# A change to a kernel

A Trainium2 kernel in raw Bass. Each change is traced through the code before it is run; then its result is given, and at the end why.

## The inputs

From the reference program:

~~~python
D_MODEL = 1024
BATCH = 1
SEQ = 256
DEPTH = 2
A_HEADS = 16
A_KV_HEADS = 4
A_HEAD_DIM = 64
A_REP = A_HEADS // A_KV_HEADS
IDX_HEADS = 8
IDX_DIM = 64
IDX_TOPK_MAX = 256
Q_BLOCK = 128
A_Q = A_HEADS * A_HEAD_DIM
A_KV = A_KV_HEADS * A_HEAD_DIM
A_IN = A_Q + 2 * A_KV + IDX_HEADS * IDX_DIM + IDX_DIM + IDX_HEADS
A_SPLITS = (A_Q, A_Q + A_KV, A_Q + 2 * A_KV, A_Q + 2 * A_KV + IDX_HEADS * IDX_DIM,
            A_Q + 2 * A_KV + IDX_HEADS * IDX_DIM + IDX_DIM)
B_HEADS = 4
B_DK = D_MODEL // 2 // B_HEADS
B_DV = D_MODEL // B_HEADS
B_GATE_RANK = 16
B_GATE_TAU = 16.0
B_CHUNK = 64
B_QK = B_HEADS * B_DK
B_V = B_HEADS * B_DV
B_IN = 2 * B_QK + 2 * B_V + B_GATE_RANK
B_SPLITS = (B_QK, 2 * B_QK, 2 * B_QK + B_V, 2 * B_QK + 2 * B_V)
D_FF = 4 * D_MODEL
ROPE_THETA = 500000.0
ROT_DIM = A_HEAD_DIM // 4
LN_EPS = 1e-5
RMS_EPS = 1e-6
DN_ALPHA = (2 * DEPTH) ** 0.25
DN_BETA = (8 * DEPTH) ** -0.25
N_A_LAYERS = (DEPTH + 1) // 2
N_B_LAYERS = DEPTH // 2
DEPTH_2 = 1
def setup_inputs(seed=0):
    out = dict(first_inputs(seed))
    for name, value in second_inputs(seed + 1).items():
        if name != "x":
            out[name + "_2"] = value
    return out
def setup_inputs(seed=0):
    import zlib
    import numpy as np
    out = dict(_drawn_inputs(seed))
    spreads = {}
    factors = {'b_b_a': 4.426,
     'b_g_norm': 8.0,
     'b_fgt_2': 32.856,
     'lam_q1_2': 4.431,
     'lam_k1_2': 3.186,
     'lam_k2_2': 2.822,
     'diff_norm_2': 2.768,
     'b_glu_2': 7.302,
     'conv_dw_b_2': 3.971,
     'conv_ln_g_2': 2.797,
     'conv_ln_b_2': 8.0,
     'b_gate_2': 8.0,
     'ffn_dw_b_2': 3.892}
    for name, (base, spread) in spreads.items():
        noise = np.random.default_rng([zlib.crc32(name.encode()), seed]).standard_normal(out[name].shape)
        drawn = base * np.exp(spread * noise) if base else spread * noise
        out[name] = __import__('jax').numpy.asarray(drawn.astype(out[name].dtype))
    for name, factor in factors.items():
        out[name] = (out[name] * factor).astype(out[name].dtype)
    return out
~~~

## The kernel

This version passes the check below. Parts that the changes do not touch are left out, as marked.

~~~python
import numpy as np
import concourse.bass as bass
from concourse import mybir
from concourse.alu_op_type import AluOpType as ALU
from contextlib import ExitStack
P = 128
S = 256
D = 1024
DB = D // P
RING = 4
UT = 16
UW = UT * P
# ... lines 13 to 30 left out
UNITS = [("iq", 2), ("k", 1), ("v", 1), ("q", 4), ("ao", 4),
         ("up00", 8), ("dn00", 8), ("up01", 8), ("dn01", 8),
         ("gq", 2), ("gk", 2), ("gv", 4), ("gr", 4), ("go", 4),
         ("up10", 8), ("dn10", 8), ("up11", 8), ("dn11", 8),
         ("aq", 2), ("ak", 2), ("av", 2), ("fq", 2), ("fk", 2), ("fv", 2),
         ("c", 4), ("s", 6), ("gate0", 4), ("br0", 2), ("gate3", 4), ("br3", 2),
         ("gate1", 4), ("br1", 2), ("gate2", 4), ("br2", 2), ("out", 4),
         ("xk", 2), ("xv", 2), ("xq", 2), ("xo", 2),
         ("fu", FB), ("fd", DB * FB // UT)]
COUNT = dict(UNITS)
U0 = {}
NU = 0
# ... lines 43 to 49 stand in the diff
    def add(name, i=0, unit=None, banks=1):
        job[name, i] = n[0]
        n[0] += banks
        if unit:
            last[U0[unit] + i] = n[0] - 1
    def units(name, count, banks=1):
        for i in range(count):
            add(name, i, name, banks)
# ... lines 58 to 64 left out
    add("ik"); units("iq", 2); add("iw"); add("rope", 0); add("rope", 1); add("rope", 2)
    units("k", 1)
    for i in range(4):
        add("idx", i)
    add("rope", 3); units("v", 1); add("idx", 4); add("idx", 5)
# ... lines 70 to 76 left out
    for layer in range(2):
        for half in range(2):
            units(f"up{layer}{half}", 8)
            if half == 0:
                units(f"dn{layer}0", 8)
        for i in range(8):
            if i == 4:
                add(f"ln{2 * layer + 1}_shift")
            add(f"dn{layer}1", i, f"dn{layer}1")
# ... lines 86 to 99 stand in the diff
    norm("pre_mix")
    units("aq", 2); add("fg")
    for name in ("ak", "av", "fq", "fk", "fv", "c", "s"):
        units(name, COUNT[name])
    add("gate0", 0, "gate0"); add("gate0", 1, "gate0"); add("ya_sq"); add("gate0", 2, "gate0"); add("ya_rstd", 0); add("ya_rstd", 1)
    add("gate0", 3, "gate0"); units("br0", 2, 2); units("gate3", 4); units("br3", 2, 2)
    add("gate1", 0, "gate1"); add("gate1", 1, "gate1"); add("conv_mean"); add("gate1", 2, "gate1"); add("conv_sq")
    add("gate1", 3, "gate1"); add("conv_rstd"); units("br1", 2, 2); units("gate2", 4); units("br2", 2, 2)
    add("out", 0, "out"); add("out", 1, "out"); add("mem_sq"); add("out", 2, "out"); add("mem_rstd"); add("out", 3, "out")
    add("xk", 0, "xk"); add("post_mix_sq"); add("xk", 1, "xk"); add("post_mix_rstd"); add("xv", 0, "xv"); add("pre_x_sq"); add("xv", 1, "xv"); add("pre_x_rstd"); units("xq", 2); units("xo", 2, 2)
    norm("post_x"); norm("pre_ffn")
    units("fu", FB)
# ... lines 112 to 117 left out
JOB, LAST = plan()
CONSTS = [("ident", P), ("ones", S), ("causal", S), ("chunk", S), ("perm", P), ("level", 7 * 64), ("scan", S),
          ("inv", 1), ("rot", 1), ("norot", 1), ("ln_eps", 1), ("rms_eps", 1), ("one", 1), ("zero", 1), ("neg", 8)]
# ... lines 121 to 124 left out
def shape_constants():
# ... lines 126 to 141 left out
    for l in range(6):
        half = 32 >> l
# ... lines 144 to 157 left out
def build(nc, units_d, x_d, mem_d, pos_d, vec_d, const_d, narrow_a_d, narrow_b_d, narrow_f_d, w_a2_d, b_fgt_d, lam_d, out_d):
# ... lines 159 to 162 left out
    with ctx:
        def sem(name):
            return ctx.enter_context(nc.semaphore(name))
        def sbuf(name, shape, dt=f32, where=ctx):
            return where.enter_context(nc.sbuf_tensor(name, shape, dt))
# ... lines 168 to 182 left out
        def const(name, a=0, b=None):
            n = dict(CONSTS)[name]
            return consts[:, CC[name] + a:CC[name] + (n if b is None else b)]
        def vcol(name, i=0):
            return vec[:, COL[name] + i:COL[name] + i + 1]
        ident, ones = const("ident"), const("ones", 0, P)
        lg = [sbuf(f"lg{i}", [P, 2, S]) for i in range(2)]
        pr = [sbuf(f"pr{i}", [P, 2, S]) for i in range(2)]
        pT = [sbuf(f"pT{i}", [P, 4, P]) for i in range(2)]
# ... lines 192 to 194 left out
        squares_of = pr + lg
        shsq = pT[0][0:1, 0:2, :].rearrange("p a s -> p (a s)")
# ... lines 197 to 207 left out
        scores, apT = lg + pr + [sc4, sc5], pT + [pT2, pT3]
        rbuf = [rbuf0, rbuf1]
        fh, fl, relu0, relu1, sqr0, sqr1 = stage(
            ("fh", [P, 16, S], f32r), ("fl", [P, 16, S], f32r), ("relu0", [P, 2, S]), ("relu1", [P, 2, S]),
            ("sqr0", [P, 2, S]), ("sqr1", [P, 2, S]))
        relu, sqr = [relu0, relu1], [sqr0, sqr1]
        narrow_b, w_a2, alow, gqT, gkT, gv_tok, rgate, gtmp, bcum, decay, qk, attnT, state1, state2 = stage(
# ... lines 215 to 222 stand in the diff
            ("fv_tok", [P, 2, 512]), ("upad", [P, 4, CPAD + S]), ("conv", [P, 4, S]), ("scpad", [P, 2, 2 + S]),
            ("sgate", [P, 4, S]), ("mtmp0", [P, 2, S]), ("mtmp1", [P, 2, S]), ("bhi", [P, 4, S], f32r),
            ("blo", [P, 4, S], f32r), ("lamv", [P, 4, 64]), ("lamt", [P, 8]), ("fgt", [8, S]), ("fc", [72, S]),
            ("bfg", [8, 1]))
        akT = gate[:, 0:4, :]
        av_tok = gate[:, 4:8, :].rearrange("p (t a) s -> p t (a s)", t=2)
# ... lines 229 to 235 left out
        lin = [ctx.enter_context(nc.psum_tensor(f"lin{i}", [P, 2, S], f32)) for i in range(RING)]
        att = [ctx.enter_context(nc.psum_tensor(f"att{i}", [P, 512], f32)) for i in range(4)]
        raw_full = [sem(f"raw_full{i}") for i in range(RING)]
        hi_ready = sem("hi_ready")
        lo_ready, pool_lo_ready = sem("lo_ready"), sem("pool_lo_ready")
        negated, added_lo = sem("negated"), [sem(f"added_lo{i}") for i in range(RING)]
        job_done = sem("job_done")
        evac = [sem(f"evac{i}") for i in range(RING)]
        x_loaded, consts_loaded, vec_loaded = sem("x_loaded"), sem("consts_loaded"), sem("vec_loaded")
        cols_loaded, iw_rows = sem("cols_loaded"), sem("iw_rows")
        pos_loaded, narrow_a_loaded, gla_loaded = sem("pos_loaded"), sem("narrow_a_loaded"), sem("gla_loaded")
        mix_loaded, mem_loaded, out_stored = sem("mix_loaded"), sem("mem_loaded"), sem("out_stored")
        split_hi, split_lo = sem("split_hi"), sem("split_lo")
        reduced, trig = sem("reduced"), sem("trig")
        roped, kswapped = sem("roped"), sem("kswapped")
        idx_acc = sem("idx_acc")
        lg_ready, neg_ready, exp_done, p_ready = sem("lg_ready"), sem("neg_ready"), sem("exp_done"), sem("p_ready")
        pT_psum, pT_sb, pv_psum, o_done = sem("pT_psum"), sem("pT_sb"), sem("pv_psum"), sem("o_done")
        a_exp, a_inv, a_scaled = sem("a_exp"), sem("a_inv"), sem("a_scaled")
        a_pT_psum, a_pT_sb = sem("a_pT_psum"), [sem("a_pT_even"), sem("a_pT_odd")]
        a_pv_psum, a_done = sem("a_pv_psum"), sem("a_done")
        z_summed, centered, squared, normed = sem("z_summed"), sem("centered"), sem("squared"), sem("normed")
        shifted, near_squared, near_added, shift_squared = sem("shifted"), sem("near_squared"), sem("near_added"), sem("shift_squared")
        paired, scaled, inv_ready = sem("paired"), sem("scaled"), sem("inv_ready")
        sqr_done, fhi, flo = sem("sqr_done"), sem("fhi"), sem("flo")
        softplus = sem("softplus")
# ... lines 262 to 267 stand in the diff
        mixed, conv_done, conv_normed, conv_tanh = sem("mixed"), sem("conv_done"), sem("conv_normed"), sem("conv_tanh")
        ff_tap, ff_conv, ff_tanh, ff_y, ff_hi, ff_lo = sem("ff_tap"), sem("ff_conv"), sem("ff_tanh"), sem("ff_y"), sem("ff_hi"), sem("ff_lo")
        dve_step, act_step = sem("dve_step"), sem("act_step")
        def counts(events):
            n, out = 0, {}
            for name, k in events:
# ... lines 274 to 300 left out
        def evacuated(eng, j, g=None):
            eng.wait_ge(evac[j % RING], per(j // RING + 1, g, 1))
        def filled(eng, j, g=None):
            eng.wait_ge(job_done, per(j + 1, g, RING))
        class Chain:
            def __init__(self, eng, s):
                self.eng, self.sem, self.n, self.g, self.step = eng, s, 0, None, 0
            def link(self, ins):
                ins.then_inc(self.sem, 1)
                self.n += 1
                self.eng.wait_ge(self.sem, per(self.n, self.g, self.step))
            def note(self, ins):
                ins.then_inc(self.sem, 1)
                self.n += 1
                return self.n
# ... lines 316 to 320 left out
        UNITS_ATT = [("D", j, t) for j in range(4) for t in range(2)] \
# ... lines 322 to 334 left out
        def att_scores(u, m):
            bank, at = (m, 0) if UNITS_ATT[u][0] == "D" else (u % 2, S * m)
# ... lines 337 to 365 left out
        def _(pool):
            def low_part(u):
                pool.wait_ge(hi_ready, u + 1)
                nc.gpsimd.tensor_tensor(wlo[u % RING][:], raw[u % RING][:], whi[u % RING][:].bitcast(f32), ALU.subtract).then_inc(pool_lo_ready, 1)
# ... lines 370 to 384 left out
        def _(pe):
            mm = nc.tensor.matmul
            def bank(j, g=None):
                if j >= RING:
                    evacuated(pe, j - RING, g)
                return lin[j % RING]
# ... lines 391 to 398 left out
            def unit_up(u, j, g=None):
                arrived(u, g)
                o = bank(j, g)
                for m in range(2):
                    for k in range(DB):
                        last = three(o[:, m, :], tile(u, m * DB + k), (xh[:, k, :], xl[:, k, :]), k == 0, k == DB - 1)
                last.then_inc(job_done, 1)
# ... lines 406 to 455 left out
            def unit_tok(u, j):
                arrived(u)
                o = bank(j)
                for t in range(2):
                    for k in range(DB):
                        at = slice(t * P, (t + 1) * P)
                        last = three(o[:, t, :], (xh[:, k, at], xl[:, k, at]), tile(u, 2 * k, 2), k == 0, k == DB - 1)
                last.then_inc(job_done, 1)
# ... lines 464 to 479 left out
            def keep_warm(n):
                for _ in range(n):
                    mm(att[0][:, 0:P], ident, ident, start=True, stop=True)
# ... lines 483 to 600 left out
            def pair_scores(p):
# ... lines 602 to 604 left out
                for m in range(2):
                    w, q = P * (m + 1), slice(m * P, m * P + P)
                    for e in range(2):
# ... lines 608 to 610 left out
                        if m:
                            last.then_inc(job_done, 1)
# ... lines 613 to 642 left out
            last.then_inc(job_done, 1)
# ... lines 644 to 649 left out
            last.then_inc(job_done, 1)
            def rope(r, raw_jobs, src):
# ... lines 652 to 655 left out
                mm(o[:, 0:n, :], const("perm"), src, start=True, stop=True).then_inc(job_done, 1)
# ... lines 657 to 661 left out
            for i in range(6):
# ... lines 663 to 671 left out
                last.then_inc(job_done, 1)
# ... lines 673 to 711 left out
            ups("gq", "gla")
            ups("gk")
            pe.wait_ge(gla_loaded, 32)
            pe.wait_ge(normed, NORMED["ln1"] + 4)
            o = bank(JOB["alow", 0])
            for k in range(DB):
                last = mm(o[0:16, 0, :], narrow_b[:, k, :], h[:, k, :], start=k == 0, stop=k == DB - 1)
            last.then_inc(job_done, 1)
            evacuated(pe, JOB["alow", 0])
            for i in range(2):
                o = bank(JOB["gate_a", i])
                for n in range(2):
# ... lines 724 to 731 stand in the diff
                o = bank(JOB["level", l])[:].rearrange("p a (b s) -> p (a b) s", s=64)
                for hd in range(4):
                    for c in range(4):
                        at = slice(c * 64, c * 64 + 64)
                        both = qk[:, 4 * (l % 2) + hd, at]
# ... lines 737 to 786 stand in the diff
                pe.wait_ge(gla_squared, hd + 1)
                for b in range(2):
                    last = token_sum(o, 2 * hd, z[:, 2 * hd + b, :], hd == b == 0, hd == 3 and b == 1, 64)
            last.then_inc(job_done, 1)
            keep_warm(3)
            for i in range(2):
                spread("gla", i, 2)
            keep_warm(9)
# ... lines 795 to 800 left out
            o = bank(JOB["fg", 0])
            for k in range(DB):
                last = mm(o[0:8, 0, :], narrow_f[:, k, :], z[:, k, :], start=k == 0, stop=k == DB - 1)
            last.then_inc(job_done, 1)
# ... lines 805 to 822 left out
            for i in range(1, 4):
                unit_up(U0["gate0"] + i, JOB["gate0", i])
                att_step(10 + i, ATT0["D"], 16)
                if i == 1:
# ... lines 827 to 830 left out
                    last.then_inc(job_done, 1)
# ... lines 832 to 846 left out
            for i in range(4):
                unit_up(U0["gate1"] + i, JOB["gate1", i])
                if i == 1:
# ... lines 850 to 853 left out
                    last.then_inc(job_done, 1)
# ... lines 855 to 924 left out
        def _(act):
            f = nc.scalar.activation
            chain = Chain(act, act_step)
            eps_ln, eps_rms, one = const("ln_eps"), const("rms_eps"), const("one")
            def two(t, c):
                return t[:, 2 * c:2 * c + 2, :]
# ... lines 931 to 1029 left out
            f(iwT[64:72, :], lin[j % RING][64:72, 0, :], ACT.Copy).then_inc(iw_rows, 1)
            for r in (0, 64):
                last = f(ikT[r:r + 64, 0, :], lin[j % RING][0:64, 0, :], ACT.Copy)
            last.then_inc(evac[j % RING], 1)
# ... lines 1034 to 1042 left out
            f(iw[:], lin[j % RING][:, :, 0:8], ACT.Copy, scale=8 ** -0.5).then_inc(evac[j % RING], 1)
            copy("k", 0, kT[:])
            for i in range(6):
# ... lines 1046 to 1051 left out
                f(rbuf[i % 2][:], lin[j % RING][:].rearrange("p a s -> p (a s)"), ACT.Relu, scale=64 ** -0.5).then_inc(evac[j % RING], 1)
            act.wait_ge(roped, 4)
            f(kswap[0:64, :, :], kT[64:128, :, :], ACT.Copy).then_inc(kswapped, 1)
            f(kswap[64:128, :, :], kT[0:64, :, :], ACT.Copy).then_inc(kswapped, 1)
# ... lines 1056 to 1066 left out
            def pair_transposed(p):
# ... lines 1068 to 1070 left out
                f(apT[2 * (p % 2)][:, 0:3, :], att[0][:, 0:3 * P].rearrange("p (n q) -> p n q", q=P), ACT.Copy).then_inc(a_pT_sb[0], 1)
            def pair_result(p):
                act.wait_ge(a_pv_psum, p + 1)
                f(qT[:, p, :], att[2 + p % 2][:, 0:S], ACT.Copy).then_inc(a_done, 1)
# ... lines 1075 to 1095 left out
            def mlp(layer):
                for half in range(2):
                    up, dn = f"up{layer}{half}", f"dn{layer}{half}"
                    base = 8 * (2 * layer + half)
                    with act.Fori(0, 2) as g:
                        for i in range(RING):
# ... lines 1102 to 1104 left out
                            f(relu[i % 2][:], lin[j % RING][:], ACT.Relu).then_inc(evac[j % RING], 1)
                            act.wait_ge(sqr_done, per(base + i + 1, g, RING))
                            f(fh[:, bass.ds(g * 8 + 2 * i, 2), :], sqr[i % 2][:], ACT.Copy).then_inc(fhi, 1)
# ... lines 1108 to 1125 left out
            for i in range(2):
                copy("gq", i, two(gqT, i), 128 ** -0.5)
            for i in range(2):
                copy("gk", i, two(gkT, i))
            j = JOB["alow", 0]
            filled(act, j)
# ... lines 1132 to 1140 stand in the diff
            def level_decay(l):
                act.wait_ge(lvl_arg, l + 1)
                f(decay[:], gtmp[:], ACT.Exp, scale=1.0 / 16).then_inc(lvl_exp, 1)
# ... lines 1144 to 1175 stand in the diff
            split("go", qk, lambda c: evacuated(act, JOB["gla_rstd", c // 2]) if c % 2 else act.wait_ge(gla_y, c // 2 + 1))
            narrow_units("go", "ln2")
            layer_norm("ln2", "mlp1", lambda m: vcol("ln_mix_b", DB + m))
            mlp(1)
            squares("pre_mix", z, is_scaled("ln3"), 4, lambda m: vcol("ln_mlp_b", DB + m))
            deviation("pre_mix", D, eps_rms)
# ... lines 1182 to 1188 left out
            chain.link(f(fc[0:8, :], fgt[:], ACT.Abs))
            chain.link(f(fc[0:8, :], fc[0:8, :], ACT.Exp, scale=-1.0))
            f(fc[0:8, :], fc[0:8, :], ACT.Ln, bias=one[0:8, :]).then_inc(fg_soft, 1)
            act.wait_ge(lam_dot, 2)
            f(lamt[:, 2:4], lamt[:, 0:2], ACT.Exp).then_inc(lam_exp, 1)
# ... lines 1194 to 1202 left out
            def branch_split(n, src, ready):
                for c in range(2):
                    ready(c)
                    f(two(bhi, c), two(src, c), ACT.Copy).then_inc(b_hi, 1)
            def gates(b, i):
# ... lines 1208 to 1212 left out
                last.then_inc(evac[j % RING], 1)
            for s in range(10):
                if s < 4:
                    unit("c", s)
                    j = JOB["c", s]
                    if s % 2 == 0:
# ... lines 1219 to 1222 left out
                        last.then_inc(evac[j % RING], 1)
                else:
# ... lines 1225 to 1227 left out
                    if i % 3 == 0:
                        if i:
                            evacuated(act, JOB["s", i - 2])
                        f(mtmp[1][:], lin[j % RING][:], ACT.Copy).then_inc(evac[j % RING], 1)
                    elif i % 3 == 2:
                        f(two(sgate, i // 3), lin[j % RING][:], ACT.Copy).then_inc(evac[j % RING], 1)
# ... lines 1234 to 1267 left out
            for i in range(2):
# ... lines 1269 to 1271 left out
                f(mtmp[i][:], two(conv, i), ACT.Tanh, scale=0.5).then_inc(conv_tanh, 1)
# ... lines 1273 to 1341 left out
        def _(dve):
            v = nc.vector
            chain = Chain(dve, dve_step)
            link = chain.link
            def two(t, c):
                return t[:, 2 * c:2 * c + 2, :]
            def over(row, n=2):
                return row[:, None, :].broadcast_to([P, n, S])
            def psum(j, g=None):
                filled(dve, j, g)
                return lin[j % RING]
            def read_out(ins, j):
                ins.then_inc(evac[j % RING], 1)
# ... lines 1355 to 1358 left out
            def next_low(name, i=None):
                for n in range(COUNT[name]) if i is None else (i,):
                    low_part(U0[name] + n + AHEAD)
# ... lines 1362 to 1371 left out
            def center(name, t, width, n=4):
                j = JOB[name + "_mean", 0]
                p = psum(j)
                for c in range(n):
                    ins = v.scalar_tensor_tensor(out=two(t, c), in0=over(p[:, 0, :]), scalar=-1.0 / width, in1=two(t, c), op0=ALU.mult, op1=ALU.add)
# ... lines 1377 to 1383 left out
            def scale(name, c, src, dst, g_name, i=0):
                j = JOB[name + "_rstd", 0]
                p = psum(j)
                for m in (2 * c, 2 * c + 1):
                    ins = v.scalar_tensor_tensor(out=dst[:, m, :], in0=src[:, m, :], scalar=vcol(g_name, i + m), in1=p[:, 0, :], op0=ALU.mult, op1=ALU.mult)
# ... lines 1389 to 1392 left out
            def layer_norm(name, layer, event, g_name, b_name):
                def bias(m):
                    return vcol(b_name, DB * layer + m)
                def low_biased(c):
                    dve.wait_ge(split_hi, SPLIT[event] + c + 1)
                    for m in (2 * c, 2 * c + 1):
                        ins = v.scalar_tensor_tensor(out=xl[:, m, :], in0=z[:, m, :], scalar=bias(m), in1=xh[:, m, :].bitcast(f32), op0=ALU.add, op1=ALU.subtract)
# ... lines 1400 to 1403 left out
                for c in range(4):
                    ins = v.scalar_tensor_tensor(out=two(z, c), in0=over(p[:, 0, :]), scalar=-1.0 / D, in1=two(z, c), op0=ALU.mult, op1=ALU.add)
# ... lines 1406 to 1433 left out
            def rms_residual(name, g_name):
# ... lines 1435 to 1437 left out
                for c in range(4):
                    for m in (2 * c, 2 * c + 1):
                        ins = v.scalar_tensor_tensor(out=z[:, m, :], in0=z[:, m, :], scalar=vcol(g_name, m), in1=p[:, 0, :], op0=ALU.mult, op1=ALU.mult)
# ... lines 1441 to 1486 left out
            def att_neg(u):
# ... lines 1488 to 1491 left out
                for m in range(2):
                    w = att_keys(u, m)
                    if k == "X":
                        mask = const("zero").broadcast_to([P, S])
                    else:
                        mask = const("chunk" if k == "D" else "causal", P * (1 - (m if t is None else t)), S)
# ... lines 1498 to 1556 left out
            for i in range(6):
# ... lines 1558 to 1560 left out
                for n, hd in enumerate(heads):
                    first = i in (0, 2) and n == 0
                    ins = v.scalar_tensor_tensor(out=work[:, t, 0:w], in0=rbuf[i % 2][:, n * w:(n + 1) * w], scalar=iw[:, t, hd:hd + 1],
# ... lines 1564 to 1580 left out
            def pair_neg(p):
                j = JOB["scores", p]
                for e in range(2):
# ... lines 1584 to 1587 left out
                    for m in range(2):
                        w = P * (m + 1)
                        last = v.tensor_tensor_reduce(out=scores[n][:, m, 0:w], in0=lin[(j + e) % RING][:, m, 0:w], in1=selbias[:, m, 0:w],
                                                      scale=-64 ** -0.5, scalar=3.0e38, op0=ALU.add, op1=ALU.min, accum_out=amax[:, n, m:m + 1])
# ... lines 1592 to 1599 left out
            def pair_transposed(p):
# ... lines 1601 to 1603 left out
                v.tensor_copy(apT[2 * (p % 2) + 1][:, 0:3, :], att[1][:, 0:3 * P].rearrange("p (n q) -> p n q", q=P)).then_inc(a_pT_sb[1], 1)
# ... lines 1605 to 1624 left out
            def mlp(layer):
                for half in range(2):
                    up, dn = f"up{layer}{half}", f"dn{layer}{half}"
                    base = 8 * (2 * layer + half)
                    with dve.Fori(0, 2) as g:
                        for i in range(RING):
# ... lines 1631 to 1634 left out
                            at = bass.ds(g * 8 + 2 * i, 2)
                            v.tensor_tensor(fl[:, at, :], sqr[i % 2][:], fh[:, at, :].bitcast(f32), ALU.subtract).then_inc(flo, 1)
# ... lines 1637 to 1644 left out
                    else:
                        ln, sq = f"ln{2 * layer + 1}", squares_of
                        for i in range(8):
# ... lines 1648 to 1651 left out
                            elif i == 6:
                                add_squares(ln, 1, 2, sq[0][:], sq[1][:])
                            elif i == 7:
# ... lines 1655 to 1657 left out
                            read_out(v.tensor_tensor(z[:, i, :], z[:, i, :], psum(j)[:, 0, :], ALU.add), j)
# ... lines 1659 to 1663 left out
            next_low("gq")
            next_low("gk")
            for i in range(2):
                j = JOB["gate_a", i]
                p = psum(j)
                for n in range(2):
                    ins = v.tensor_scalar(gtmp[:, 2 * i + n, :], p[:, n, :], vcol("b_b_a", 2 * i + n), None, ALU.add)
# ... lines 1671 to 1682 stand in the diff
            def level_args(l):
                half = 32 >> l
                if l:
                    dve.wait_ge(lvl_exp, l)
                b, out = [x.rearrange("p (n two w) -> p n two w", two=2, w=half) for x in (flat_b, flat_t)]
                r = b[:, :, 0, half - 1:half].broadcast_to([P, 4 * S // (2 * half), half])
                v.tensor_tensor(out[:, :, 0, :], r, b[:, :, 0, :], ALU.subtract)
                v.tensor_tensor(out[:, :, 1, :], b[:, :, 1, :], r, ALU.subtract).then_inc(lvl_arg, 1)
# ... lines 1691 to 1697 stand in the diff
                    ins = v.tensor_tensor(part[0], part[1], part[2], ALU.mult)
                ins.then_inc(lvl_qk, 1)
            def level_sum(l):
# ... lines 1701 to 1769 stand in the diff
                link(ins)
            for i in range(3):
                evacuated(dve, JOB["gr", i])
                gated(i)
            next_low("gr", 3)
            gr_silu(3)
            evacuated(dve, JOB["gr", 3])
            gated(3)
            inverse("gla", 8)
            for hd in range(4):
                j = JOB["gla_rstd", hd // 2]
                p = psum(j)
                if hd % 2:
                    ins = v.scalar_tensor_tensor(out=two(qk, hd), in0=two(rgate, hd), scalar=0.5, in1=over(p[:, 1, :]), op0=ALU.mult, op1=ALU.mult)
                    read_out(ins, j)
                else:
                    ins = v.scalar_tensor_tensor(out=two(qk, hd), in0=two(rgate, hd), scalar=0.5, in1=over(p[:, 0, :]), op0=ALU.mult, op1=ALU.mult)
                    ins.then_inc(gla_y, 1)
                if hd:
                    low("go", qk, hd - 1)
# ... lines 1790 to 1815 left out
            def conv_taps(n0, n1):
                for n in range(n0, min(n1, 4 * CONV_K)):
# ... lines 1818 to 1823 left out
                    else:
                        ins = v.scalar_tensor_tensor(out=conv[:, b, :], in0=x, scalar=w, in1=conv[:, b, :], op0=ALU.mult, op1=ALU.add)
# ... lines 1826 to 1839 left out
            def branch_low(n, src):
                for c in range(2):
                    dve.wait_ge(b_hi, 2 * n + c + 1)
                    v.tensor_tensor(two(blo, c), two(src, c), two(bhi, c).bitcast(f32), ALU.subtract).then_inc(b_lo, 1)
            def branch_sum(n, b, i, event=None):
                for c in (2 * i, 2 * i + 1):
# ... lines 1846 to 1851 left out
                    else:
                        ins = v.scalar_tensor_tensor(out=two(z, c), in0=t[:], scalar=0.5, in1=two(z, c), op0=ALU.mult, op1=ALU.add)
# ... lines 1854 to 1858 left out
            for s in range(10):
                next_low(*(("c", s) if s < 4 else ("s", s - 4)))
                if s < 4 and s % 2:
# ... lines 1862 to 1865 left out
                    for m in range(2):
                        b = s - 1 + m
                        ins = v.scalar_tensor_tensor(out=upad[:, b, CPAD:], in0=p[:, m, :], scalar=vcol("b_glu_2", b), in1=mtmp[0][:, m, :], op0=ALU.add, op1=ALU.mult)
# ... lines 1869 to 1884 left out
            for i in range(1, 4):
# ... lines 1886 to 1889 left out
                elif i == 3:
                    for c in range(2):
                        j = JOB["ya_rstd", c]
                        p = psum(j)
                        for n in range(2):
                            hd = 2 * c + n
                            ins = v.scalar_tensor_tensor(out=aqT[:, hd, :], in0=aqT[:, hd, :], scalar=hvec[:, 40:41], in1=p[:, n, :], op0=ALU.mult, op1=ALU.mult)
# ... lines 1897 to 1925 left out
            for b in range(4):
                ins = v.scalar_tensor_tensor(out=conv[:, b, :], in0=conv[:, b, :], scalar=vcol("conv_ln_g_2", b), in1=p[:, 0, :], op0=ALU.mult, op1=ALU.mult)
# ... lines 1928 to 1979 left out
            for s in range(FB + 2):
                if s < FB:
# ... lines 1982 to 1984 left out
                    for m in range(2):
                        x, acc, b = fpad[u % 2][:, m, :], fconv[:, u % 2, m, :], FB * m + u
                        link(v.scalar_tensor_tensor(out=acc, in0=x[:, 1:1 + S], scalar=vcol("ffn_dw_2", 2 * FB + b), in1=acc, op0=ALU.mult, op1=ALU.add))
                        ins = v.scalar_tensor_tensor(out=acc, in0=x[:, 2:2 + S], scalar=vcol("ffn_dw_2", 4 * FB + b), in1=acc, op0=ALU.mult, op1=ALU.add)
# ... lines 1989 to 2031 left out
         "gq": tiles_up(b, pairs(0, 4)), "gk": tiles_up(b, pairs(512, 4)), "gv": tiles_tok(b, 1024, 4),
         "gr": tiles_up(b, pairs(2048, 8)), "go": tiles_up(i["b_w_o"][0], pairs(0, 8)),
# ... lines 2034 to 2040 left out
        for half in range(2):
# ... lines 2042 to 2083 left out
~~~

## The check

Each version is built for the chip and then run in the instruction-level simulator with its race detector on. The run must end, and the outputs must be finite and agree with the reference within bounds. A version can fail by a data race, a semaphore race, a deadlock, NaN or inf, wrong values, a read of memory that it has not written, or a refusal by the build. The simulator fills memory that was never written with NaN and refuses most reads of bytes that still belong to an earlier tile. The race detector takes semaphore waits and drains, with what follows from them, as order. Queue order serves between TensorE's matmuls and transposes, except in the row-tile case below; on another engine it does not order a compute instruction's write after an earlier compute instruction's read, whatever the distance. It also counts as data races, when nothing orders them, two engines on one PSUM bank and 32-partition quadrant, reads included; two matmuls from different row tiles of one tiling mode into one bank and quadrant; and two Pool instructions in which different Q7 cores both read or both write the same 16 partitions, the cores being counted from each operand's start partition. A wait on an engine's compute instruction covers its earlier compute instructions. Most reads of SBUF or PSUM bytes last written under another tensor's name are refused, padding included.

## Change 1, to the kernel above

~~~diff
--- before.py
+++ after.py
@@ -43,7 +43,7 @@
 for _name, _n in UNITS:
     U0[_name] = NU
     NU += _n
-GLA_FILL = {1: ("gr", 0), 3: ("gr", 1)}
+GLA_FILL = {1: ("gr", 0), 4: ("gr", 1), 5: ("gr", 2)}
 DMA_LOWS = [U0[name] + i for name in ("s", "gate0") for i in range(COUNT[name])]
 def plan():
     job, last, n = {}, {}, [0]
@@ -86,14 +86,13 @@
         norm(f"ln{2 * layer + 1}", True)
         if layer == 0:
             units("gq", 2); units("gk", 2); add("alow"); add("gate_a", 0); add("gate_a", 1)
-            units("gv", 4)
-            for l in range(7):
+            add("level", 6); units("gv", 3); add("kd", 0); add("kd", 1); add("gv", 3, "gv")
+            for l in range(6):
                 if l in GLA_FILL:
                     add(*GLA_FILL[l], GLA_FILL[l][0])
                 add("level", l)
-            add("gr", 2, "gr"); add("kd", 0); add("kd", 1); add("state", 0); add("state", 1)
-            for i in range(4):
-                add("gla_o", i)
+                if l == 2:
+                    add("state", 0); add("state", 1)
             add("gr", 3, "gr")
             add("gla_sq"); add("gla_rstd", 0); add("gla_rstd", 1)
             narrow_units("go", "ln2")
@@ -215,8 +214,10 @@
             ("narrow_b", [P, DB, 16]), ("w_a2", [16, 512]), ("alow", [16, S]), ("gqT", [P, 4, S]), ("gkT", [P, 4, S]),
             ("gv_tok", [P, 2, D]), ("rgate", [P, 8, S]), ("gtmp", [P, 4, S]), ("bcum", [P, 4, S]), ("decay", [P, 4, S]),
             ("qk", [P, 8, S]), ("attnT", [P, 8, 64]), ("state1", [P, 4, S]), ("state2", [P, 4, S]))
-        attnD = z[:, 4:8, :].rearrange("p a (b s) -> p (a b) s", s=P)
-        state = [bcum, state1, state2]
+        state0 = [t[:].rearrange("p a s -> p (a s)").rearrange("p (b s) -> p b s", s=S) for t in pT]
+        k_decay, b_exp = rgate[:, 0:4, :], rgate[:, 4:8, :]
+        def state_of(c, hd):
+            return state0[hd // 2][:, hd % 2, :] if c == 0 else (state1, state2)[c - 1][:, hd, :]
         (narrow_f, aqT, gate, fqT, fkT, fv_tok, upad, conv, scpad, sgate, mtmp0, mtmp1, bhi, blo, lamv, lamt, fgt, fc,
          bfg) = stage(
             ("narrow_f", [P, DB, 8]), ("aqT", [P, 4, S]), ("gate", [P, 8, S]), ("fqT", [P, 4, S]), ("fkT", [P, 4, S]),
@@ -262,6 +263,7 @@
         gr_tanh, lvl_arg, lvl_exp, lvl_qk, attn_acc = sem("gr_tanh"), sem("lvl_arg"), sem("lvl_exp"), sem("lvl_qk"), sem("attn_acc")
         state_psum, state_ready = sem("state_psum"), sem("state_ready")
         kd_ready, q_decayed, gla_squared, gla_y = sem("kd_ready"), sem("q_decayed"), sem("gla_squared"), sem("gla_y")
+        k_left, b_decayed, state_copied, gla_out, gla_read = sem("k_left"), sem("b_decayed"), sem("state_copied"), sem("gla_out"), sem("gla_read")
         fg_soft, fc_ready = sem("fg_soft"), sem("fc_ready")
         lam_dot, lam_exp = sem("lam_dot"), sem("lam_exp")
         ya_squared, b_y, b_hi, b_lo = sem("ya_squared"), sem("b_y"), sem("b_hi"), sem("b_lo")
@@ -724,8 +726,6 @@
                     hd = 2 * i + n
                     last = mm(o[:, n, :], w_a2[:, hd * P:(hd + 1) * P], alow[:], start=True, stop=True)
                 last.then_inc(job_done, 1)
-            for i in range(4):
-                unit_tok(U0["gv"] + i, JOB["gv", i])
             def level(l):
                 if l < 6:
                     pe.wait_ge(lvl_qk, l + 1)
@@ -737,50 +737,71 @@
                         keys, queries = (both, both) if l < 6 else (gkT[:, hd, at], gqT[:, hd, at])
                         last = mm(o[64 * (c % 2):64 * (c % 2) + 64, hd * 2 + c // 2, :], keys, queries, start=True, stop=True)
                 last.then_inc(job_done, 1)
-            for l in range(7):
+            def states():
+                for t in range(2):
+                    evacuated(pe, JOB["kd", t])
+                for i in range(4):
+                    evacuated(pe, JOB["gv", i])
+                for c in range(3):
+                    t, r = c // 2, slice(64 * (c % 2), 64 * (c % 2) + 64)
+                    for i in range(2):
+                        o = bank(JOB["state", i]) if c == 0 else att[2 * c - 2 + i][:].rearrange("p (a s) -> p a s", s=S)
+                        for n in range(2):
+                            hd = 2 * i + n
+                            last = mm(o[:, n, :], pr[t][:].rearrange("p a s -> p (a s)")[r, hd * P:(hd + 1) * P], gv_tok[r, t, hd * S:(hd + 1) * S], start=True, stop=True)
+                        last.then_inc(state_psum if c else job_done, 1)
+            def gla_bank(t, i):
+                return att[2 * t + i][:].rearrange("p (b s) -> p b s", s=P)
+            def across_chunks():
+                pe.wait_ge(state_copied, 2)
+                pe.wait_ge(q_decayed, 2)
+                pe.wait_ge(state_ready, 4)
+                for t in range(2):
+                    for i in range(2):
+                        o = gla_bank(t, i)
+                        first = True
+                        for n in range(2):
+                            hd = 2 * i + n
+                            for dv in range(2):
+                                for c in (1,) if t == 0 else (2, 3):
+                                    mm(o[:, 2 * n + dv, 64 * (c % 2):64 * (c % 2) + 64], state_of(c - 1, hd)[:, dv * P:(dv + 1) * P],
+                                       lg[i][:, n, c * 64:c * 64 + 64], start=first, stop=False)
+                                    first = False
+            def in_chunks():
+                pe.wait_ge(attn_acc, 6)
+                for i in range(2):
+                    for turn in range(2):
+                        for n in range(2):
+                            hd = 2 * i + n
+                            for dv in range(2):
+                                at = slice(hd * S + dv * P, hd * S + dv * P + P)
+                                for half in range(2):
+                                    t, r = half ^ turn, slice(64 * half, 64 * half + 64)
+                                    last = mm(gla_bank(t, i)[:, 2 * n + dv, r], gv_tok[r, t, at], attnT[r, hd * 2 + t, :], start=False, stop=turn == n == dv == 1)
+                    last.then_inc(gla_out, 1)
+            for i in range(2):
+                evacuated(pe, JOB["gq", i])
+                evacuated(pe, JOB["gk", i])
+            level(6)
+            for i in range(4):
+                if i == 3:
+                    pe.wait_ge(kd_ready, 1)
+                    for t in range(2):
+                        o = bank(JOB["kd", t])[:].rearrange("p a s -> p (a s)")
+                        for hd in range(4):
+                            last = nc.tensor.transpose(o[:, hd * P:(hd + 1) * P], qk[:, 4 + hd, t * P:(t + 1) * P], ident)
+                        last.then_inc(job_done, 1)
+                unit_tok(U0["gv"] + i, JOB["gv", i])
+            for l in range(6):
                 if l in GLA_FILL:
                     name, i = GLA_FILL[l]
                     unit_up(U0[name] + i, JOB[name, i])
+                if l == 4:
+                    across_chunks()
                 level(l)
-            unit_up(U0["gr"] + 2, JOB["gr", 2])
-            pe.wait_ge(kd_ready, 1)
-            for t in range(2):
-                o = bank(JOB["kd", t])[:].rearrange("p a s -> p (a s)")
-                for hd in range(4):
-                    last = nc.tensor.transpose(o[:, hd * P:(hd + 1) * P], qk[:, hd, t * P:(t + 1) * P], ident)
-                last.then_inc(job_done, 1)
-            kd_tok = gtmp[:].rearrange("p (t a) s -> p t (a s)", t=2)
-            keep_warm(5)
-            pe.wait_ge(attn_acc, 7)
-            pe.wait_ge(q_decayed, 1)
-            for t in range(2):
-                evacuated(pe, JOB["kd", t])
-            for i in range(4):
-                evacuated(pe, JOB["gv", i])
-            for c in range(3):
-                t, r = c // 2, slice(64 * (c % 2), 64 * (c % 2) + 64)
-                for i in range(2):
-                    o = bank(JOB["state", i]) if c == 0 else att[2 * c - 2 + i][:].rearrange("p (a s) -> p a s", s=S)
-                    for n in range(2):
-                        hd = 2 * i + n
-                        last = mm(o[:, n, :], kd_tok[r, t, hd * P:(hd + 1) * P], gv_tok[r, t, hd * S:(hd + 1) * S], start=True, stop=True)
-                    last.then_inc(state_psum if c else job_done, 1)
-            for t in range(2):
-                for i in range(2):
-                    o = bank(JOB["gla_o", 2 * t + i])[:].rearrange("p a (b s) -> p (a b) s", s=P)
-                    if t == 0:
-                        evacuated(pe, JOB["state", i])
-                    else:
-                        pe.wait_ge(state_ready, 2 + i + 1)
-                    for n in range(2):
-                        hd = 2 * i + n
-                        for dv in range(2):
-                            at = slice(hd * S + dv * P, hd * S + dv * P + P)
-                            mm(o[:, 2 * n + dv, :], gv_tok[:, t, at], attnD[:, hd * 2 + t, :], start=True, stop=False)
-                            for c in (1,) if t == 0 else (2, 3):
-                                last = mm(o[:, 2 * n + dv, 64 * (c % 2):64 * (c % 2) + 64], state[c - 1][:, hd, dv * P:(dv + 1) * P],
-                                          gqT[:, hd, c * 64:c * 64 + 64], start=False, stop=c != 2)
-                    last.then_inc(job_done, 1)
+                if l == 2:
+                    states()
+            in_chunks()
             unit_up(U0["gr"] + 3, JOB["gr", 3])
             o = bank(JOB["gla_sq", 0])
             for hd in range(4):
@@ -1132,9 +1153,17 @@
             f(alow[:], lin[j % RING][0:16, 0, :], ACT.Copy).then_inc(evac[j % RING], 1)
             for i in range(2):
                 evacuated(act, JOB["gate_a", i])
-            chain.link(f(decay[:], gtmp[:], ACT.Abs))
-            chain.link(f(decay[:], decay[:], ACT.Exp, scale=-1.0))
-            f(decay[:], decay[:], ACT.Ln, bias=one).then_inc(softplus, 1)
+                last = f(two(decay, i), two(gtmp, i), ACT.Abs)
+                if i == 0:
+                    chain.note(last)
+            chain.link(last)
+            for i in range(2):
+                last = f(two(decay, i), two(decay, i), ACT.Exp, scale=-1.0)
+                if i == 0:
+                    chain.note(last)
+            chain.link(last)
+            for i in range(2):
+                f(two(decay, i), two(decay, i), ACT.Ln, bias=one).then_inc(softplus, 1)
             def gla_fill(name, i):
                 unit(name, i)
                 f(two(rgate, i), lin[JOB[name, i] % RING][:], ACT.Tanh, scale=0.5).then_inc(gr_tanh, 1)
@@ -1144,32 +1173,35 @@
             for i in range(4):
                 copy("gv", i, gv_tok[:, :, i * S:(i + 1) * S])
                 if i == 1:
+                    act.wait_ge(k_left, 1)
+                    f(b_exp, bcum[:], ACT.Exp, scale=1.0 / 16).then_inc(b_decayed, 1)
+                    f(k_decay, k_decay, ACT.Exp, scale=-1.0 / 16).then_inc(b_decayed, 1)
                     level_decay(0)
+                elif i == 2:
+                    for t in range(2):
+                        j = JOB["kd", t]
+                        filled(act, j)
+                        f(pr[t][:].rearrange("p a s -> p (a s)"), lin[j % RING][:].rearrange("p a s -> p (a s)"), ACT.Copy).then_inc(evac[j % RING], 1)
             for l in range(6):
                 if l < 5:
                     level_decay(l + 1)
+                if l == 2:
+                    for i in range(2):
+                        j = JOB["state", i]
+                        filled(act, j)
+                        f(state0[i], lin[j % RING][:], ACT.Copy).then_inc(state_copied, 1)
+                        act.wait_ge(state_copied, i + 1)
+                        act.sem_inc(evac[j % RING], 1)
                 if l in GLA_FILL:
+                    if l == 5:
+                        act.wait_ge(state_ready, 4)
                     gla_fill(*GLA_FILL[l])
-            act.wait_ge(lvl_arg, 7)
-            f(decay[:], bcum[:], ACT.Exp, scale=1.0 / 16).then_inc(lvl_exp, 1)
-            f(gtmp[:], gtmp[:], ACT.Exp, scale=-1.0 / 16).then_inc(lvl_exp, 1)
-            gla_fill("gr", 2)
-            act.wait_ge(kd_ready, 1)
-            kd_tok = gtmp[:].rearrange("p (t a) s -> p t (a s)", t=2)
-            for t in range(2):
-                j = JOB["kd", t]
-                filled(act, j)
-                f(kd_tok[:, t, :], lin[j % RING][:].rearrange("p a s -> p (a s)"), ACT.Copy).then_inc(evac[j % RING], 1)
-            for t in range(2):
-                for i in range(2):
-                    j = JOB["gla_o", 2 * t + i]
-                    filled(act, j)
-                    f(qk[:, 4 * i:4 * i + 4, t * P:(t + 1) * P], lin[j % RING][:].rearrange("p a (b s) -> p (a b) s", s=P), ACT.Copy).then_inc(evac[j % RING], 1)
+            for i in range(2):
+                act.wait_ge(gla_out, i + 1)
+                for t in range(2):
+                    f(qk[:, 4 * i:4 * i + 4, t * P:(t + 1) * P], att[2 * t + i][:].rearrange("p (b s) -> p b s", s=P), ACT.Copy).then_inc(gla_read, 1)
             for hd in range(4):
-                if hd % 2 == 0:
-                    evacuated(act, JOB["gla_o", 2 + hd // 2])
-                if hd == 2:
-                    evacuated(act, JOB["gla_o", 3])
+                act.wait_ge(gla_read, 2 if hd < 2 else 4)
                 f(two(z, hd), two(qk, hd), ACT.Square).then_inc(gla_squared, 1)
             gla_fill("gr", 3)
             deviation("gla", S, eps_rms, 8)
@@ -1671,12 +1703,17 @@
                 read_out(ins, j)
             evacuated(dve, JOB["gate_a", 0])
             evacuated(dve, JOB["gate_a", 1])
-            dve.wait_ge(softplus, 1)
-            link(v.tensor_scalar(gtmp[:], gtmp[:], 0.0, None, ALU.min))
-            link(v.tensor_tensor(gtmp[:], gtmp[:], decay[:], ALU.subtract))
-            for hd in range(4):
-                ins = v.tensor_tensor_scan(out=bcum[:, hd, :], data0=const("scan"), data1=gtmp[:, hd, :], initial=0.0, op0=ALU.mult, op1=ALU.add)
-                link(ins)
+            j = JOB["level", 6]
+            mask = const("level", 64 * 6, 64 * 7)[:, None, :].broadcast_to([P, 8, 64])
+            read_out(v.tensor_tensor(attnT[:], psum(j)[:].rearrange("p a (b s) -> p (a b) s", s=64), mask, ALU.mult), j)
+            evacuated(dve, j)
+            next_low("gv", 0)
+            for i in range(2):
+                dve.wait_ge(softplus, i + 1)
+                link(v.tensor_scalar(two(gtmp, i), two(gtmp, i), 0.0, None, ALU.min))
+                link(v.tensor_tensor(two(gtmp, i), two(gtmp, i), two(decay, i), ALU.subtract))
+                for hd in (2 * i, 2 * i + 1):
+                    link(v.tensor_tensor_scan(out=bcum[:, hd, :], data0=const("scan"), data1=gtmp[:, hd, :], initial=0.0, op0=ALU.mult, op1=ALU.add))
             flat_b = bcum[:].rearrange("p a s -> p (a s)")
             flat_t = gtmp[:].rearrange("p a s -> p (a s)")
             masked = z[:, 0:2, :].rearrange("p a (b s) -> p (a b) s", s=64)
@@ -1691,7 +1728,9 @@
             def level_pairs(l):
                 half = 32 >> l
                 dve.wait_ge(lvl_exp, l + 1)
-                if l >= 2:
+                if l == 1:
+                    filled(dve, JOB["kd", 1])
+                elif l >= 2:
                     filled(dve, JOB["level", l - 2])
                 for side, src in ((0, gkT), (1, gqT)):
                     part = [t.rearrange("p a (n two w) -> p (a n) two w", two=2, w=half)[:, :, side, :] for t in (qk[:, 4 * (l % 2):4 * (l % 2) + 4, :], src[:], decay[:])]
@@ -1701,69 +1740,58 @@
                 j = JOB["level", l]
                 p = psum(j)[:].rearrange("p a (b s) -> p (a b) s", s=64)
                 mask = const("level", 64 * l, 64 * l + 64)[:, None, :].broadcast_to([P, 8, 64])
-                if l == 0:
-                    read_out(v.tensor_tensor(attnT[:], p, mask, ALU.mult), j)
-                    evacuated(dve, j)
-                    return
                 read_out(v.tensor_tensor(masked, p, mask, ALU.mult), j)
                 evacuated(dve, j)
-                if l < 6:
-                    v.tensor_tensor(attnT[:], attnT[:], masked, ALU.add).then_inc(attn_acc, 1)
-                    dve.wait_ge(attn_acc, l)
-                    return
-                for r in (0, 64):
-                    v.tensor_tensor(attnD[r:r + 64, :, r:r + 64], attnT[r:r + 64], masked[r:r + 64], ALU.add).then_inc(attn_acc, 1)
+                v.tensor_tensor(attnT[:], attnT[:], masked, ALU.add).then_inc(attn_acc, 1)
+                dve.wait_ge(attn_acc, l + 1)
             def gr_silu(i):
                 j = JOB["gr", i]
                 dve.wait_ge(gr_tanh, i + 1)
                 read_out(v.scalar_tensor_tensor(out=two(rgate, i), in0=two(rgate, i), scalar=1.0, in1=lin[j % RING][:], op0=ALU.add, op1=ALU.mult), j)
-            next_low("gv", 0)
+            flat_k = k_decay.rearrange("p a (c w) -> p (a c) w", w=64)
+            b = flat_b.rearrange("p (n w) -> p n w", w=64)
+            v.tensor_tensor(flat_k, b, b[:, :, 63:64].broadcast_to([P, 16, 64]), ALU.subtract).then_inc(k_left, 1)
+            level_args(0)
             next_low("gv", 1)
-            level_args(0)
-            link(v.memset(attnD[:], 0.0))
+            for i in range(2):
+                evacuated(dve, JOB["gq", i])
+                evacuated(dve, JOB["gk", i])
+            dve.wait_ge(b_decayed, 2)
+            v.tensor_tensor(qk[:, 4:8, :], gkT[:], k_decay, ALU.mult).then_inc(kd_ready, 1)
             next_low("gv", 2)
             next_low("gv", 3)
-            for i in range(2):
-                evacuated(dve, JOB["gq", i])
-                evacuated(dve, JOB["gk", i])
+            def carry(c):
+                for i in range(2):
+                    dve.wait_ge(state_psum, 2 * c - 1 + i)
+                    if c == 2:
+                        dve.wait_ge(state_ready, i + 1)
+                    else:
+                        dve.wait_ge(state_copied, i + 1)
+                    for n in range(2):
+                        hd = 2 * i + n
+                        ins = v.scalar_tensor_tensor(out=state_of(c, hd), in0=state_of(c - 1, hd), scalar=b_exp[:, hd, c * 64 + 63:c * 64 + 64],
+                                                     in1=att[2 * c - 2 + i][:, n * S:(n + 1) * S], op0=ALU.mult, op1=ALU.add)
+                    ins.then_inc(state_ready, 1)
             for l in range(6):
                 level_pairs(l)
                 if l < 5:
                     level_args(l + 1)
-                else:
-                    dve.wait_ge(lvl_exp, 6)
-                    b = flat_b.rearrange("p (n w) -> p n w", w=64)
-                    v.tensor_tensor(flat_t.rearrange("p (n w) -> p n w", w=64), b, b[:, :, 63:64].broadcast_to([P, 16, 64]), ALU.subtract).then_inc(lvl_arg, 1)
+                if l == 0:
+                    for i in range(2):
+                        v.tensor_tensor(lg[i][:], two(gqT, i), two(b_exp, i), ALU.mult).then_inc(q_decayed, 1)
                 if l in GLA_FILL:
                     next_low(*GLA_FILL[l])
                 if l - 1 in GLA_FILL:
                     gr_silu(GLA_FILL[l - 1][1])
                 if l:
                     level_sum(l - 1)
+                if l == 3:
+                    carry(1)
+                    carry(2)
             level_sum(5)
-            dve.wait_ge(lvl_exp, 8)
-            v.tensor_tensor(qk[:, 0:4, :], gkT[:], gtmp[:], ALU.mult).then_inc(kd_ready, 1)
-            level_sum(6)
-            v.tensor_tensor(gqT[:], gqT[:], decay[:], ALU.mult).then_inc(q_decayed, 1)
-            next_low("gr", 2)
             gr_silu(2)
-            for i in range(2):
-                j = JOB["state", i]
-                read_out(v.tensor_copy(two(state[0], i), psum(j)[:]), j)
-                evacuated(dve, j)
-            for c in (1, 2):
-                for i in range(2):
-                    dve.wait_ge(state_psum, 2 * c - 1 + i)
-                    if c == 2:
-                        dve.wait_ge(state_ready, i + 1)
-                    for n in range(2):
-                        hd = 2 * i + n
-                        ins = v.scalar_tensor_tensor(out=state[c][:, hd, :], in0=state[c - 1][:, hd, :], scalar=decay[:, hd, c * 64 + 63:c * 64 + 64],
-                                                     in1=att[2 * c - 2 + i][:, n * S:(n + 1) * S], op0=ALU.mult, op1=ALU.add)
-                    ins.then_inc(state_ready, 1)
             def gated(hd):
-                evacuated(dve, JOB["gla_o", hd // 2])
-                evacuated(dve, JOB["gla_o", 2 + hd // 2])
+                dve.wait_ge(gla_read, 2 * (hd // 2) + 2)
                 for dv in range(2):
                     m = 2 * hd + dv
                     ins = v.scalar_tensor_tensor(out=rgate[:, m, :], in0=rgate[:, m, :], scalar=vcol("b_g_norm", dv), in1=qk[:, m, :], op0=ALU.mult, op1=ALU.mult)
~~~

### Trace

1. Hunks in order.
 - GLA_FILL becomes {1: gr0, 4: gr1, 5: gr2}.
 - plan(): level 6 first, kd between gv2 and gv3, state0/1 after level 2, gla_o removed.
 - Buffers: attnD dropped. state0 sits on pT, k_decay/b_exp on rgate, state_of is added.
 - Five semaphores are added.
 - PE: states, across_chunks and in_chunks; outputs go to att[0..3].
 - ACT: softplus by halves, b_exp/k_decay exps, kd into pr, state into pT, att read to qk.
 - DVE: level 6 mask first, scans by halves, k_left, q into lg, carry, gated on gla_read.

2. Does plan order match PE order? With level6 = n: gv0..2 = n+1..n+3, kd = n+4, n+5, gv3 = n+6, level0 n+7, gr0 n+8, level1 n+9, level2 n+10, state n+11, n+12, level3 n+13, gr1 n+14, level4 n+15, gr2 n+16, level5 n+17, gr3 n+18. PE issues level(6), gv0..2, kd at `if i == 3`, gv3, then fills before `level(l)` and `states()` after level(2). The numbering agrees.

3. Do the ring waits form a cycle? The kd0 bank needs level6 evacuated, which DVE does before its softplus wait. state0 needs level0 (`level_sum(0)` at l=1), and state1 needs gr0 (`gr_silu(0)` at l=2). gr1 needs level2, summed at DVE l=3. level4 needs state0, which ACT releases at its l=2 with `act.sem_inc(evac[...], 1)` after `wait_ge(state_copied, i + 1)`. ACT issues level_decay(3) before that copy, and it needs lvl_arg 4, given at DVE l=2. DVE carry at l=3 needs state_copied and state_psum, both reachable since PE has issued states after level(2). across_chunks needs state_ready 4 from l=3. No cycle appears.

4. Softplus halves: `chain.note` on the first, `chain.link` on the last, and the wait count includes both, so each stage is finished. DVE waits `softplus` i+1 and reads two(decay, i) only. Each min, subtract and scan is linked.

5. rgate aliases. k_left orders the ACT in-place exp after the DVE write. b_decayed 2 orders the DVE product after both exps. gr0 at ACT l=1 overwrites rgate[0:2]; ACT has already passed `filled` for kd, which PE issued after kd_ready, so k_decay has been read. gr2 overwrites rgate[4:6], part of b_exp; `act.wait_ge(state_ready, 4)` covers both carries and the earlier q products. gr1 touches rgate[2:4] only.

6. qk. kd is in qk[:, 4:8]. level_pairs(1) rewrites it after `filled(dve, JOB["kd", 1])`. level_pairs(0) uses 0:4. ACT rewrites qk after gla_out, which PE raises behind level(5).

7. attnT. Level 6 writes all 8 blocks through the mask and is evacuated, then six adds bring attn_acc to 6, each followed by `dve.wait_ge(attn_acc, l + 1)`. PE waits for 6, so no partial sum is read. `masked` on z[:, 0:2] is finished before ACT squares into z, because gla_out follows attn_acc 6.

8. pr holds [P, 512] per t and is read by PE after `evacuated(pe, JOB["kd", t])`. state0[i] is [P, 2, 256] over 512 elements of pT[i], matching lin's [P, 2, 256]. Some earlier users of pr, lg and pT stand in omitted layer-norm lines; the printed `squares_of` and `shsq` give the same tensors, written again before being read here.

9. states(): c=0 reads rows 0:64 into lin banks, c=1 rows 64:128 into att[0], att[1], c=2 rows 0:64 into att[2], att[3]. No bank gets both row tiles, and it uses `start=True` per disjoint column range. This part holds.

10. across_chunks accumulation. For each bank `first` is true once, clearing that bank's bits in all four quadrants, and the rest have start=False. In the t=0 bank only columns 64..127 of each block are written; columns 0..63 keep clear bits and are overwritten by in_chunks. The bits rule in the Trainium skill's PSUM page gives the right sum. The old contents, carry inputs, were read before state_ready 4.

11. in_chunks, row tiles. The stationary operand is `gv_tok[r, t, at]` and the moving one `attnT[r, hd * 2 + t, :]`, with r = 0:64 for half 0 and 64:128 for half 1. These are K=64 matmuls from different row tiles, M=128, so each output covers all four quadrants. The removed code used the zero-padded attnD with K=128, one tile. Is a bank shared between row tiles? Run i=0:
 - turn 0: half 0 gives t = 0, so row tile 0 writes att[0]; half 1 gives t = 1, so row tile 64 writes att[2]. This repeats for four (n, dv).
 - turn 1: half 0 gives t = 0^1 = 1, so row tile 0 writes att[2]; half 1 gives t = 0, so row tile 64 writes att[0].

12. At the turn boundary the last matmul of turn 0 is (n=1, dv=1, half=1): row tile 64 into att[2], columns of block 3, 64:128. The next instruction is (turn 1, n=0, dv=0, half=0): row tile 0 into att[2], block 0, columns 0:64. Is there a wait between them? The loop body is only the `mm` call; the sole increment is `last.then_inc(gla_out, 1)` after both turns, and the sole wait is `attn_acc, 6` before i=0. Nothing orders them. att[0] has the same pair: turn 0 half 0 against turn 1 half 1.

13. Do disjoint columns help? The PSUM page of the Trainium skill says that different row tiles may not access one bank at the same time and that software must synchronise them. Queue order does not serve across row tiles of one tiling mode in one bank and quadrant in the check. The `turn` loop separates row tiles only within a turn; the switch itself is bare. For i=1 the same happens in att[1] and att[3].

14. Remaining places. ACT reads att[0], att[2] after gla_out 1 while PE fills att[1], att[3]: different banks. `keep_warm(3)` into att[0] follows gla_squared 4, hence gla_read. `gated` waits for gla_read 2 or 4. These hold.

15. Weighing: semaphores, aliases and accumulation bits close on printed lines. The unsynchronised change of row tile in one PSUM bank at the turn boundary exists on every schedule, since it is a property of adjacent instructions. The forecast is a data race reported on the att banks in in_chunks; the values alone would probably agree.

Verdict before the run: it fails with a data race (chance of passing: 10 in 100).

### Result

The version failed with a data race.

~~~text
PsumBankConflict: PSUM bank conflict (core 0): PE WRITE(att2) and the earlier PE WRITE(att2) both use PSUM bank 6, partitions 0-31, and nothing orders them: the earlier instruction is PE instruction #3073 and engine PE is only synchronized with PE instructions through #3065. PSUM collision: two Tensor Engine matmuls from different row tiles (stationary operands at SBUF partitions 64 and 0, tiling mode 64x128) write the same PSUM bank quadrant (partitions 0-127 and 0-127) without ordering. The PE array runs different row tiles of one tiling mode concurrently; on trn2 this is NRT error 1004 (PSUM_COLLISION) at 4 or more fp32 columns per matmul and silently wrong sums at 1-2 columns.
Prior Instruction I-3364 :  PE Matmult out=[dt.float32@att2_set+448:[[512, 128], [1, 64]]] in=[dt.float32@attnT_set+32960:[[512, 64], [1, 64]], dt.float32@gv_tok_set+132480:[[2048, 64], [1, 128]]] start_tensor_calc=False stop_tensor_calc=False tile_size=(64, 128) tile_position=(64, 0) 
Current Instruction I-3365 :  PE Matmult out=[dt.float32@att2_set:[[512, 128], [1, 64]]] in=[dt.float32@attnT_set+64:[[512, 64], [1, 64]], dt.float32@gv_tok_set+1024:[[2048, 64], [1, 128]]] start_tensor_calc=False stop_tensor_calc=False tile_size=(64, 128) tile_position=(0, 0) 
~~~

## Trying a fix

Steps 11 to 13 found this. PE #3073 (I-3364, row tile 64, att2+448) closes turn 0; I-3365 (row tile 0, att2+0) opens turn 1. The bound #3065 is the state before turn 0's eight matmuls, whose only wait is `attn_acc`. Each turn switch needs a completion wait.

~~~diff
--- before.py
+++ after.py
@@ -779,5 +779,7 @@
                                     t, r = half ^ turn, slice(64 * half, 64 * half + 64)
                                     last = mm(gla_bank(t, i)[:, 2 * n + dv, r], gv_tok[r, t, at], attnT[r, hd * 2 + t, :], start=False, stop=turn == n == dv == 1)
-                    last.then_inc(gla_out, 1)
+                        last.then_inc(gla_out, 1)
+                        if turn == 0:
+                            pe.wait_ge(gla_out, 2 * i + 1)
             for i in range(2):
                 evacuated(pe, JOB["gq", i])
@@ -1198,5 +1200,5 @@
                     gla_fill(*GLA_FILL[l])
             for i in range(2):
-                act.wait_ge(gla_out, i + 1)
+                act.wait_ge(gla_out, 2 * i + 2)
                 for t in range(2):
                     f(qk[:, 4 * i:4 * i + 4, t * P:(t + 1) * P], att[2 * t + i][:].rearrange("p (b s) -> p b s", s=P), ACT.Copy).then_inc(gla_read, 1)
~~~

Each turn now ends with an increment, and PE waits for counts 1 and 3 before the row tiles exchange banks. That wait covers all eight matmuls of turn 0, for both pairs of banks. ACT reads at counts 2 and 4, so both turns are finished. Every increment comes from PE in order, so none races with a wait. The main risk is a second fault in the output path behind `in_chunks`, which the first run never reached. Chance of passing: 84 in 100.

The patched version passed the check.

The run confirms that the wait at each turn switch closes the conflict, and nothing behind `in_chunks` failed; the patched version was not run on a chip. The patch cures the fault and keeps the change's 64-row matmuls. It gives up the overlap of turn 0's tail with turn 1's start on PE, once per `i`. The printed `states` needs no such wait, since each bank there gets one row tile.

## Why change 1 failed

The deciding rule is stated by the message and by the Trainium skill's PSUM page: matmuls from different row tiles of one tiling mode must not write one bank and quadrant without ordering, and disjoint columns do not help. Before the change, zero-padded `attnD` with `gv_tok[:, t, at]` made these full-height matmuls of one row tile. A chip would be harmed too: the page measured error 1004 at 4 or more fp32 columns, and these matmuls have 64. This kernel on a chip: not run.

The trace in hindsight. The forecast of a data race was right. Steps 11 to 13 decided it: they find the two row tiles in one bank, the adjacent pair at the switch and the missing wait. The recounted job order of step 2 (level 6 at n, gr3 at n+18), the ring waits of step 3 and the `attn_acc` count of step 7 agree with the code. Step 8 rested on left-out lines for some earlier users of pr, lg and pT. Step 15's guess about the values of the failing version was not tested, since the run stopped at the conflict. Apart from the `gla_out` increments and waits, the patched version leaves the code of steps 3 to 10 alone, so its pass supports them in the simulator, the accumulation over `across_chunks` and `in_chunks` included.

To carry over. When a full-height matmul is split into matmuls from different row tiles of one tiling mode, whether or not they accumulate, list the stationary operand's start partition against the output's bank and quadrants for every matmul between two waits, adjacent or not, including where an outer loop turns over; each bank and quadrant needs one row tile, or a wait or an explicit drain at the switch that covers the earlier tile's writes there.
